# A change to a kernel

A Trainium2 kernel in Tile. Each change is traced through the code before it is run; then its result is given, and at the end why.

## The inputs

From the reference program:

~~~python
D_MODEL = 1024
BATCH = 1
SEQ = 1024
DEPTH = 1
PLE_DIM = 256
ATT_HEADS = 8
ATT_KV_HEADS = 2
HEAD_DIM = 64
ATT_WIDTH = ATT_HEADS * HEAD_DIM
KV_WIDTH = ATT_KV_HEADS * HEAD_DIM
WINDOW = 128
BLOCK_Q = 128
ROPE_THETA = 10000.0
RWKV_HEADS = 8
RWKV_HEAD = 64
RWKV_WIDTH = RWKV_HEADS * RWKV_HEAD
DECAY_LORA = 64
AAA_LORA = 64
GATE_LORA = 128
RWKV_GN_EPS = 64e-5
ATT_COLS = ATT_WIDTH + 2 * KV_WIDTH
SHIFT_COLS = 3 * RWKV_WIDTH + DECAY_LORA + AAA_LORA + GATE_LORA
GATE_COLS = 2 * D_MODEL
IN_WIDTH = ATT_COLS + SHIFT_COLS + GATE_COLS
N_GROUPS = 4
EXPERTS_PER_GROUP = 8
N_EXPERTS = N_GROUPS * EXPERTS_PER_GROUP
TOP_K = 2
D_EXPERT = 512
MOE_BLOCK = 256
NORM_EPS = 1e-6
NEG_INF = -1e30
kernel_name = "hybrid_swa_rwkv7_hiermoe_block"
~~~

The reference program's inputs, by name, type and shape:

~~~text
x: float32 [1, 1024, 1024]
p: float32 [1, 1, 1024, 256]
positions: int32 [1, 1024]
ln_mix: float32 [1, 1024]
w_in: float32 [1, 1024, 4608]
mu_shift: float32 [1, 1792]
w0: float32 [1, 512]
w_decay_up: float32 [1, 64, 512]
a0: float32 [1, 512]
w_aaa_up: float32 [1, 64, 512]
w_gate_up: float32 [1, 128, 512]
k_k: float32 [1, 512]
k_a: float32 [1, 512]
r_k: float32 [1, 512]
ln_x_w: float32 [1, 512]
ln_x_b: float32 [1, 512]
sinks: float32 [1, 8]
w_branch_att: float32 [1, 512, 1024]
w_branch_rwkv: float32 [1, 512, 1024]
w_out: float32 [1, 1024, 1024]
ln_moe: float32 [1, 1024]
w_group: float32 [1, 1024, 4]
b_group: float32 [1, 4]
w_expert: float32 [1, 1024, 32]
b_expert: float32 [1, 32]
w_gate_e: float32 [1, 32, 1024, 512]
w_up_e: float32 [1, 32, 1024, 512]
w_down_e: float32 [1, 32, 512, 1024]
ln_ple: float32 [1, 1024]
w_ple_gate: float32 [1, 1024, 1024]
w_ple_proj: float32 [1, 256, 1024]
ln_final: float32 [1024]
~~~

## The kernel

This version passes the check below. Parts that the changes do not touch are left out, as marked.

~~~python
import math
from contextlib import ExitStack, nullcontext
from itertools import chain
import concourse.bass as bass
import concourse.tile as tile
from concourse import mybir
from concourse._compat import with_exitstack
F32 = mybir.dt.float32
F32R = mybir.dt.float32r
I32 = mybir.dt.int32
U32 = mybir.dt.uint32
AF = mybir.ActivationFunctionType
ALU = mybir.AluOpType
AX = mybir.AxisListType
PSUM = bass.MemoryType.PSUM
DRAM = bass.MemoryType.DRAM
S = 1024
D = 1024
NT = 8
NE = 32
CAP = 88
KEEP = {"1": (29, 36, 36, 999), "0": (50, 999), "x": (0, 999)}
NOV = 24
NEC = 12
ROUTE_LAG = 7
F_FR, F_PR, F_CH, F_INV = 2, 1, 1, 2
DE = 512
NS = 2.0 ** 26
NEP = {"ep": 4, "eb": 5}
VEC = {}
# ... lines 31 to 33 left out
    VEC[_n] = slice(_o, _o + _c)
    _o += _c
NV = _o
CA = {}
# ... lines 38 to 42 left out
NCA = _o
CB = {}
# ... lines 45 to 49 left out
NCB = _o
def _splits(c, bits, n):
    out = []
    for _ in range(n):
        m, e = math.frexp(c)
        q = math.floor(m * (1 << bits))
        p = math.ldexp(q, e - bits)
        out.append(p)
        c -= p
    return out
class Kern:
    def __init__(self, tc, a):
        self.tc, self.nc, self.a = tc, tc.nc, a
    def mm(self, out, l, r, start=True, stop=True, skip=False):
        return self.nc.tensor.matmul(out, l, r, start=start, stop=stop, skip_group_check=skip)
    def tr(self, out, in_):
        k = in_.shape[0]
        return self.nc.tensor.transpose(out, in_, self.ident[:k, :k])
    def ptile(self, tag="w", bufs=None):
        return self.ps.tile([128, 512], F32, name="ps_" + tag, tag="py" if tag == "mm2" else tag, bufs=bufs or self.psb[tag])
    def blk(self, z, name, dt=F32):
        pool, n = self.big[z]
        return pool.tile([128, 4096], dt, name=name, tag="b" + z, bufs=n)
    def split_into(self, hi, lo, raw):
        self.nc.scalar.activation(hi, raw, AF.Copy)
        self.nc.vector.tensor_sub(lo, raw, hi.bitcast(F32))
    def split(self, raw, n, tag, bufs=2, eng=None):
        nc = self.nc
        shp = list(raw.shape)
        wh = self.wp.tile(shp, F32R, name=tag + "h", tag=tag + "h", bufs=bufs)
        wl = self.wp.tile(shp, F32R, name=tag + "l", tag=tag + "l", bufs=bufs)
        nc.scalar.activation(wh, raw, AF.Copy)
        (eng or nc.vector).tensor_tensor(wl, raw, wh.bitcast(F32), op=ALU.subtract)
        return wh, wl
    def stage_a_load(self, xp, ts):
        xs = []
        for t in ts:
            x = xp.tile([128, D], F32, name="x", bufs=8)
            self.nc.sync.dma_start(x, self.a["x"][t * 128:(t + 1) * 128, :])
            xs.append(x)
        return xs
    def stage_a(self, xp, xs, hh, hl, hf):
        nc = self.nc
        for x in xs:
# ... lines 94 to 96 left out
        sl = slice(hf * 512, hf * 512 + 512)
# ... lines 98 to 103 left out
        for k in range(8):
# ... lines 105 to 112 left out
            nc.vector.scalar_tensor_tensor(hl[k][:, sl], p, g, hh[k][:, sl].bitcast(F32),
                                           op0=ALU.mult, op1=ALU.subtract)
    def gemm_steps(self, p, wh, wl, hh, hl, hf, nk, k0=0, k1=None):
        sl = slice(hf * 512, hf * 512 + 512)
        for k in range(k0, k1 or nk):
            self.mm(p, wh[:, k, :], hh[k][:, sl], start=(k == 0), stop=False)
            self.mm(p, wh[:, k, :], hl[k][:, sl], start=False, stop=False)
            self.mm(p, wl[:, k, :], hh[k][:, sl], start=False, stop=(k == nk - 1))
            yield
    def chunk_gemm(self, wh, wl, hh, hl, hf, nk=8, tag="mm"):
        p = self.ptile(tag)
        for _ in self.gemm_steps(p, wh, wl, hh, hl, hf, nk):
            pass
        return p
    def w_cols(self, w, c0, n=128, nk=8):
        raw = self.wp.tile([128, 8, 128], F32, name="raw", tag="raw", bufs=2)
        v = raw[:, :nk, :n]
        self.nc.sync.dma_start(v, w.rearrange("(k p) n -> p k n", p=128)[:, :, c0:c0 + n])
        return v
    def w_chunks(self, w, c0, c1, nk=8):
        for c in range(c0 // 128, c1 // 128):
            wh, wl = self.split(self.w_cols(w, c * 128, nk=nk), 128, "w")
            yield c, wh, wl
    def stage_b_rwkv(self, hh, hl):
        nc = self.nc
        for c, wh, wl in self.w_chunks(self.a["w_in"], 768, 2560):
# ... lines 139 to 141 left out
            for hf in range(2):
                p = self.chunk_gemm(wh, wl, hh, hl, hf)
                t1 = self.ep.tile([128, 512], F32, name="t1", tag="ep", bufs=NEP["ep"])
# ... lines 145 to 154 left out
    def qkv_out(self, c, hf, p):
        t1 = self.ep.tile([128, 512], F32, name="t1", tag="ep", bufs=NEP["ep"])
        self.nc.scalar.activation(t1, p, AF.Copy)
        self.nc.sync.dma_start(self.qkvd[c, :, hf * 512:hf * 512 + 512], t1)
    def stage_b_qkv(self, hh, hl, c0):
        for c, wh, wl in self.w_chunks(self.a["w_in"], c0 * 128, 768):
            for hf in range(2):
                self.qkv_out(c, hf, self.chunk_gemm(wh, wl, hh, hl, hf))
    def stage_b_gates(self, hh, hl):
# ... lines 164 to 166 left out
        for c in range(20, 36):
# ... lines 168 to 172 left out
            for hf, k0, k1 in order:
# ... lines 174 to 178 left out
                t1 = self.ep.tile([128, 512], F32, name="t1", tag="ep", bufs=NEP["ep"])
# ... lines 180 to 182 left out
    def fill(self, n):
        for _ in range(n):
            next(self.filler, None)
    def rope_tables(self, pool):
        nc = self.nc
        MAGIC = 12582912.0
        n = 256
        pi = pool.tile([128, 8], I32, name="pos_i")
        nc.sync.dma_start(pi, self.a["positions"].rearrange("(t p) -> p t", p=128))
        pf = pool.tile([128, 8], F32, name="pos_f")
        nc.vector.tensor_copy(pf, pi)
        r = pool.tile([128, 8, 32], F32, name="rp_r")
        k = pool.tile([128, 8, 32], F32, name="rp_k")
        kh = pool.tile([128, 8, 32], F32, name="rp_kh")
# ... lines 197 to 216 left out
    def att_block(self, n, ap):
        nc = self.nc
        cs = self.cos_sin
        tok = slice(n * 128, n * 128 + 128)
        cos = cs[:, n, 0, :]
        def rope(p, nh, dst_add):
            v = p.rearrange("p (h s f) -> p h s f", h=nh, s=2)
            ra = ap.tile([128, 8, 2, 32], F32, name="ra", bufs=1)[:, :nh]
            rb = ap.tile([128, 8, 2, 32], F32, name="rb", bufs=1)[:, :nh]
            nc.vector.tensor_tensor(ra, v, cos[:, None, None, :].to_broadcast([128, nh, 2, 32]), op=ALU.mult)
            for s in range(2):
                nc.vector.tensor_tensor(rb[:, :, s, :], v[:, :, 1 - s, :],
                                        cs[:, n, 1 + s, None, :].to_broadcast([128, nh, 32]), op=ALU.mult)
            dst_add(ra, rb)
        qkv = ap.tile([128, 6, 128], F32, name="qkv", bufs=2)
# ... lines 232 to 235 left out
        qr = ap.tile([128, 512], F32, name="qr", bufs=1)
# ... lines 237 to 241 left out
        kr = ap.tile([128, 2, 2, 64], F32, name="kr", bufs=1)
        def kadd(ra, rb):
            f = lambda t: t.rearrange("p h s f -> p h (s f)")[:, :, None, :].to_broadcast([128, 2, 2, 64])
            nc.vector.tensor_add(kr, f(ra), f(rb))
        rope(pk[:, 0:128], 2, kadd)
        V = ap.tile([128, 128], F32, name="V", bufs=3)
# ... lines 248 to 251 left out
        qT = ap.tile([128, 4, 128], F32, name="qT", bufs=2)
# ... lines 253 to 256 left out
        kT = ap.tile([128, 2, 128], F32, name="kT", bufs=3)
# ... lines 258 to 261 left out
        sm = ap.tile([128, 4, 2, 256], F32, name="sm", bufs=1)
        mx = ap.tile([128, 8], F32, name="mx", bufs=2)
# ... lines 264 to 278 left out
        nm = ap.tile([128, 8], F32, name="nm", bufs=2)
        nc.vector.tensor_max(nm, mx, self.sinks)
        se = ap.tile([128, 8], F32, name="se", bufs=2)
# ... lines 282 to 284 left out
        den = ap.tile([128, 8], F32, name="den", bufs=2)
# ... lines 286 to 290 left out
        py = self.ptile("py")
# ... lines 292 to 294 left out
        for j in range(4):
# ... lines 296 to 300 left out
            PT = ap.tile([128, 512], F32, name="PT", bufs=2)
# ... lines 302 to 312 left out
        yT = ap.tile([128, 4, 128], F32, name="yT", bufs=1)
        nc.scalar.activation(yT.rearrange("p a b -> p (a b)"), py, AF.Copy)
        nc.sync.dma_start(self.yaT.rearrange("c p t -> p c t")[:, :, tok], yT)
    def rwkv_front(self, b, rp):
        nc = self.nc
        st = {}
        tok = slice(b * 128, b * 128 + 128)
        zr = rp.tile([128, 14, 128], F32, name="zr", bufs=1)
        nc.sync.dma_start(zr, self.zT.rearrange("c p t -> p c t")[:, :, tok])
        vs = rp.tile([128, 4, 2, 64], F32, name="vs", bufs=1)
# ... lines 323 to 327 left out
        f = lambda n: rp.tile([128, 4, 128], F32, name=n, tag="f", bufs=5)
        flat = lambda t: t.rearrange("p a b -> p (a b)")
        bc = lambda n: self.vec[:, VEC[n]][:, :, None].to_broadcast([128, 4, 128])
        xw = rp.tile([128, 128], F32, name="xw", bufs=1)
# ... lines 332 to 337 left out
        nc.scalar.activation(flat(sg), p, AF.Tanh, scale=0.5)
# ... lines 339 to 347 left out
        ex = rp.tile([128, 4, 2, 65], F32, name="ex", bufs=1)
        ei = rp.tile([128, 4, 2, 64], F32, name="ei", bufs=1)
        pv = pl.rearrange("p (a c t) -> p a c t", a=4, c=2)
        nc.scalar.activation(ex[:, :, :, 1:65], pv, AF.Exp)
        nc.scalar.activation(ei, pv, AF.Exp, scale=-1.0)
        nc.scalar.activation(ex[:, :, :, 0:1], ei[:, :, :, 63:64], AF.Copy)
        el = rp.tile([128, 4, 2, 1], F32, name="el", bufs=3)
# ... lines 355 to 360 left out
        nn = rp.tile([128, 8], F32, name="nn", bufs=2)
# ... lines 362 to 377 left out
        nc.scalar.activation(flat(na), flat(na), AF.Identity, scale=-0.5, bias=self.mhalf)
# ... lines 379 to 384 left out
        bk = rp.tile([128, 4, 2, 2, 64], F32, name="bk", bufs=1)
        stk = rp.tile([128, 4, 2, 2, 128], F32, name="stk", bufs=2)
# ... lines 387 to 400 left out
        bonus = rp.tile([128, 4, 128], F32, name="bonus", bufs=2)
        nc.vector.tensor_tensor(bonus, p.rearrange("p (a b) -> p a b", a=4), v, op=ALU.mult)
        st["bonus"] = bonus
        xg = rp.tile([128, 128], F32, name="xg", bufs=2)
# ... lines 405 to 408 left out
    def rwkv_pairs(self, b, st, rp):
        nc = self.nc
        bk, stk = st["bk"], st["stk"]
        ab = rp.tile([128, 2, 4, 128], F32, name="ab", bufs=2)
# ... lines 413 to 429 left out
        x = rp.tile([128, 2, 4, 64], F32, name="xd", tag="f", bufs=5)
        nc.vector.tensor_tensor(x, ab[:, :, :, 0:64], self.ca[:, CA["dm"]][:, None, None, :].to_broadcast([128, 2, 4, 64]),
                                op=ALU.mult)
        xc = rp.tile([128, 8, 16], F32, name="xc", bufs=1)
        nc.vector.tensor_reduce(xc, x.rearrange("p c j (q t) -> p (c j) t q", q=4), op=ALU.add, axis=AX.X)
        nc.sync.dma_start(dA.rearrange("cj p t -> p cj t"), xc)
        sa = rp.tile([64, 16, 16], F32, name="sa", bufs=1)
        nc.sync.dma_start(sa, dA.rearrange("cj (q s) t -> (cj q) s t", q=8))
        T = rp.tile([64, 2, 16, 16], F32, name="T16", bufs=1)
        tmp = rp.tile([64, 128], F32, name="sub", bufs=1)
# ... lines 440 to 449 left out
        dc = rp.tile([128, 16, 16], F32, name="dc", bufs=1)
        nc.sync.dma_start(dc, dT.rearrange("z cj p t -> p (z cj) t"))
        st["dc"] = dc
    def rwkv_tokmajor(self, b, st, rp):
# ... lines 454 to 456 left out
        for c in range(2):
# ... lines 458 to 460 left out
            t = rp.tile([128, 4, 128], F32, name="bkt", bufs=3)
# ... lines 462 to 464 left out
        svu = [rp.tile([128, 4, 2, 64], F32, name="svu", bufs=4) for _ in range(2)]
# ... lines 466 to 473 left out
    def rwkv_inverse(self, b, st, rp):
# ... lines 475 to 480 left out
        n = lambda name: rp.tile(shp, F32, name=name, tag="td", bufs=4)
# ... lines 482 to 493 left out
        for i in range(3):
# ... lines 495 to 498 left out
            x = n("x") if i < 2 else rp.tile(shp, F32, name="tt", bufs=2)
# ... lines 500 to 502 left out
    def rwkv_chunk(self, b, c, st, nxt, rp):
# ... lines 504 to 506 left out
            st["py"] = [self.ptile("py") for _ in range(2)]
# ... lines 508 to 522 left out
        zs = rp.tile([128, 4, 64], F32, name="zs", bufs=2)
# ... lines 524 to 531 left out
        if not last:
# ... lines 533 to 538 left out
            fc = rp.tile([128, 4, 1], F32, name="fc", bufs=2)
            nc.gpsimd.tensor_tensor(fc, el[:, :, c], eln, op=ALU.mult)
            tmp = rp.tile([128, 4, 64], F32, name="tmp", bufs=2)
# ... lines 542 to 549 left out
    def rwkv_out(self, b, st, rp):
        nc = self.nc
        fy = [p[:, :256].rearrange("p (a v) -> p a v", a=4) for p in st["py"]]
        g = lambda n: rp.tile([128, 4, 128], F32, name=n, tag="g", bufs=2)
        st8 = rp.tile([128, 8], F32, name="st8", bufs=2)
# ... lines 555 to 563 left out
        vr = rp.tile([128, 8], F32, name="vr", bufs=2)
# ... lines 565 to 584 left out
        st = sts[b]
# ... lines 586 to 597 left out
    def rwkv_first(self, sts, rp):
        st = sts[0] = self.rwkv_front(0, rp)
        self.rwkv_pairs(0, st, rp)
        self.rwkv_tokmajor(0, st, rp)
        self.rwkv_inverse(0, st, rp)
    def mixer_consts(self, cp):
        nc, a = self.nc, self.a
        self.ca = cp.tile([128, NCA], F32, name="ca")
        self.ident = cp.tile([128, 128], F32, name="ident")
        nc.sync.dma_start(self.ident, a["ca"][:, CA["ident"]])
        self.omu = cp.tile([128, 14], F32, name="omu")
        self.zlast = cp.tile([128, 14], F32, name="zlast")
        self.ha0 = cp.tile([128, 4], F32, name="ha0")
        self.nka = cp.tile([128, 4], F32, name="nka")
        self.omka = cp.tile([128, 4], F32, name="omka")
        self.wdw0 = cp.tile([128, 512], F32, name="wdw0")
        self.wa = cp.tile([128, 512], F32, name="wa")
        self.wg = cp.tile([128, 512], F32, name="wg")
        self.rkb = cp.tile([128, 4, 128], F32, name="rkb")
        self.sinks = cp.tile([128, 8], F32, name="sinks")
        self.sm = cp.tile([128, 4, 64], F32, name="s_master")
        self.one = cp.tile([128, 1], F32, name="one")
        nc.vector.memset(self.one, 1.0)
        self.mhalf = cp.tile([128, 1], F32, name="mhalf")
# ... lines 622 to 637 left out
    def common(self, ctx):
        nc, tc = self.nc, self.tc
        gp = ctx.enter_context(tc.tile_pool(name="glob", bufs=1))
        self.gp = gp
        self.vec = gp.tile([128, NV], F32, name="vec")
        nc.sync.dma_start(self.vec, self.a["vec"])
        self.eps6 = gp.tile([128, 1], F32, name="eps6")
        nc.vector.memset(self.eps6, 1e-6)
        self.epsg = gp.tile([128, 1], F32, name="epsg")
        nc.vector.memset(self.epsg, 64e-5)
        dp = ctx.enter_context(tc.tile_pool(name="dram", bufs=1, space=DRAM))
        self.zT = dp.tile([14, 128, S], F32, name="zT")
        self.qkvd = dp.tile([6, 128, S], F32, name="qkvd")
        self.dA = [dp.tile([8, 128, 16], F32, name=f"dA{i}") for i in range(2)]
        self.dT = [dp.tile([2, 8, 128, 16], F32, name=f"dT{i}") for i in range(2)]
        self.gT = dp.tile([16, 128, S], F32, name="gT")
        self.yaT = dp.tile([4, 128, S], F32, name="yaT")
        self.yrT = dp.tile([4, 128, S], F32, name="yrT")
        self.mA = dp.tile([8, 128, S], F32, name="mA")
        self.x2d = dp.tile([S, D], F32, name="x2d")
        self.h2d = dp.tile([S, D], F32, name="h2d")
        self.yb = dp.tile([2 * S, D], F32, name="yb")
        self.ovt = dp.tile([NOV * CAP, 4], F32, name="ovt")
        self.ps = ctx.enter_context(tc.tile_pool(name="ps", bufs=1, space=PSUM))
        self.psb = {"mm": 2, "w": 2, "c": 2, "py": 2, "mm2": 2}
    def mixer(self):
        tc, nc = self.tc, self.nc
        R = dict(side="right")
        self.c_w = ExitStack()
        self.wp = self.c_w.enter_context(tc.tile_pool(name="wp", bufs=1, **R))
        self.ep = self.c_w.enter_context(tc.tile_pool(name="ep", bufs=1, **R))
        c_m = ExitStack()
        self.mixer_consts(c_m.enter_context(tc.tile_pool(name="mc", bufs=1, **R)))
        hb = [self.blk("0", f"h{i}", F32R) for i in range(4)]
        hh, hl = ([hb[k // 4 * 2 + i][:, (k % 4) * S:(k % 4 + 1) * S] for k in range(8)] for i in range(2))
        with tc.tile_pool(name="xp", bufs=1) as xp:
# ... lines 674 to 683 left out
        with tc.tile_pool(name="qk", bufs=1) as ap:
            self.stage_b_qkv(hh, hl, 2)
            self.cos_sin = ap.tile([128, 8, 3, 32], F32, name="cos_sin")
# ... lines 687 to 691 left out
        with tc.tile_pool(name="rp", bufs=1) as rp:
# ... lines 693 to 699 left out
    def lazy(f):
        yield from f()
    def load_y(self, z, src, name, pool):
        hi, lo = self.blk(z, name + "h", F32R), self.blk(z, name + "l", F32R)
        y = tuple([t[:, c * S:c * S + S] for c in range(4)] for t in (hi, lo))
        for h in range(2):
            for c in range(4):
                sl = slice(c * S + h * 512, c * S + h * 512 + 512)
                t = pool.tile([128, 512], F32, name="ysp", tag="ep", bufs=NEP[pool.name])
                self.nc.sync.dma_start(t, src[c, :, h * 512:h * 512 + 512])
                self.split_into(hi[:, sl], lo[:, sl], t)
            yield y
    def branch_w(self, name, c2):
        raw = self.wp.tile([128, 4, 256], F32, name="raw", tag="raw", bufs=2)
        self.nc.sync.dma_start(raw, self.a[name].rearrange("(k p) n -> p k n", p=128)[:, :, c2 * 256:c2 * 256 + 256])
        return self.split(raw, 256, "w")
    def branch(self, name, y, br, emit, tags, pool, w=None):
# ... lines 717 to 719 left out
        for c2 in range(4):
            (wh, wl), w = w, self.branch_w(name, c2 + 1) if c2 < 3 else None
            for i in range(2):
                c = 2 * c2 + i
                cs = slice(i * 128, i * 128 + 128)
                for h in range(2):
                    g = pool.tile([128, 512], F32, name="g", tag="ep", bufs=NEP[pool.name])
# ... lines 727 to 731 left out
    def branch_a(self):
        for y in self.load_y("0", self.yaT, "ya", self.ep):
            pass
        def emit(c, h, g, p):
            self.nc.vector.tensor_tensor(g, g, p, op=ALU.mult)
            self.nc.sync.dma_start(self.mA[c, :, h * 512:h * 512 + 512], g)
        yield from self.branch("w_branch_att", y, 0, emit, ("mm",), self.ep)
    def branch_b(self, eb):
        ly = self.load_y("1", self.yrT, "yb", eb)
        next(ly)
        for _ in self.filler:
# ... lines 743 to 747 left out
        def emit(c, h, g, p):
            ma = self.ep.tile([128, 512], F32, name="ma", tag="ep", bufs=NEP["ep"])
            nc.sync.dma_start(ma, self.mA[c, :, h * 512:h * 512 + 512])
            nc.vector.tensor_tensor(g, g, p, op=ALU.mult)
            nc.vector.tensor_add(g, g, ma)
            for q in range(2):
                sl = slice(c * 256, c * 256 + 256)
                self.split_into(self.mhi[2 * h + q][:, sl], self.mlo[2 * h + q][:, sl], g[:, q * 256:q * 256 + 256])
        for _ in self.branch("w_branch_rwkv", y, 1, emit, ("mm", "c"), eb):
            pass
    def load_wo(self):
        v = self.a["w_out"].rearrange("(k p) n -> p k n", p=128)
        w = []
        for n, z in enumerate("02"):
            lo, hi = self.blk(z, f"wol{n}", F32R), self.blk(z, f"woh{n}", F32R)
            for k in range(0, 8, 2):
                sl = slice(k * 512, k * 512 + 1024)
                raw = self.wp.tile([128, 2, 512], F32, name="raw", tag="raw", bufs=2)
                self.nc.sync.dma_start(raw, v[:, k:k + 2, n * 512:n * 512 + 512])
                self.split_into(hi[:, sl], lo[:, sl], raw.rearrange("p k n -> p (k n)"))
            w.append([[t[:, k * 512:k * 512 + 512] for k in range(8)] for t in (hi, lo)])
        return w
    def mean_sq(self, pool, x, tag):
        jk = pool.tile([128, D], F32, name="jk", tag="jk", bufs=1)
        m = pool.tile([128, 1], F32, name=tag + "m", tag=tag + "m", bufs=4)
        self.nc.scalar.activation(jk, x, AF.Square, accum_out=m)
        return m
    def rsqrt1(self, pool, m, tag, f=1.0):
        V = self.nc.vector
        r = pool.tile([128, 1], F32, name=tag + "r", tag=tag + "r", bufs=2)
        s = pool.tile([128, 1], F32, name=tag + "s", tag=tag + "s", bufs=2)
# ... lines 779 to 787 left out
    def rsqrt(self, pool, m, tag, bufs=2):
        nc = self.nc
        shp = list(m.shape)
        r = pool.tile(shp, F32, name=tag + "r", tag=tag + "r", bufs=bufs)
        s = pool.tile(shp, F32, name=tag + "s", tag=tag + "s", bufs=bufs)
# ... lines 793 to 795 left out
        for _ in range(3):
# ... lines 797 to 800 left out
    def w_out(self, pool, w, rt):
        nc, a = self.nc, self.a
        tags = ("mm", "c")
        self.logits = self.ptile("py")
        sq = [pool.tile([128, 2], F32, name=f"x2q{i}") for i in range(NT)]
        xs = [[None, None] for _ in range(NT)]
        side = []
        def run():
            for g in list(side):
                if next(g, None) is None:
                    side.remove(g)
        for s in range(2 * NT):
            n, i = s // NT, s % NT
            (wh, wl), tok, sl = w[n], slice(i * 128, i * 128 + 128), slice(n * 512, n * 512 + 512)
            x = xs[i][n] = pool.tile([128, 512], F32, name="x2", bufs=10)
# ... lines 816 to 825 left out
            jk = pool.tile([128, 512], F32, name="jk", tag="h2", bufs=3)
# ... lines 827 to 832 left out
    def route_consts(self, pool, keep):
        nc, a = self.nc, self.a
        self.cb = pool.tile([128, NCB], F32, name="cb")
        nc.sync.dma_start(self.cb, a["cb"])
        self.lnm = pool.tile([128, D], F32, name="lnm")
        nc.sync.dma_start(self.lnm, a["ln_moe"][None, :].to_broadcast([128, D]))
        self.wr = pool.tile([128, 8, 36], F32, name="wr")
# ... lines 840 to 843 left out
        self.br = pool.tile([128, 36], F32, name="br")
        nc.sync.dma_start(self.br[:, 0:4], a["b_group"][None, :].to_broadcast([128, 4]))
        nc.sync.dma_start(self.br[:, 4:36], a["b_expert"][None, :].to_broadcast([128, 32]))
        self.M = keep.tile([128, NT, 2, 32], F32, name="M")
        self.pk = keep.tile([128, NT, 2], F32, name="pk")
        self.C = pool.tile([128, NT + 1, 32], F32, name="C")
        nc.vector.memset(self.C[:, 0], 0.0)
        self.val = keep.tile([128, NT, 2, 4], F32, name="val")
        nc.vector.memset(self.val, 0.0)
        tok = self.cb[:, CB["tok"]]
# ... lines 854 to 856 left out
        self.jrow = keep.tile([128, NOV], F32, name="jrow")
        nc.vector.tensor_copy(self.jrow, self.cb[:, CB["jrow"]])
        self.slots = self.ptile("py")
    def route_norm(self, pool, i, xs, sq):
        nc, V = self.nc, self.nc.vector
        m = pool.tile([128, 1], F32, name="rmm", bufs=2)
        V.tensor_add(m, sq[:, 0:1], sq[:, 1:2])
        r = self.rsqrt1(pool, m, "rm")
        for n in range(2):
            sl = slice(n * 512, n * 512 + 512)
            h = pool.tile([128, 512], F32, name="h2", tag="h2", bufs=3)
            nc.scalar.activation(h, xs[n], AF.Copy, scale=r)
            nc.gpsimd.tensor_tensor(h, h, self.lnm[:, sl], op=ALU.mult)
            nc.sync.dma_start(self.h2d[i * 128:i * 128 + 128, sl], h)
        return r
    def route_logits(self, pool, rt, i, x, r, q):
# ... lines 873 to 877 left out
        hT = pool.tile([128, 4, 128], F32, name="h2T", bufs=2)
# ... lines 879 to 888 left out
    def route_tile(self, rt, i, r, pl):
        nc, V, cb = self.nc, self.nc.vector, self.cb
        cnt = [0]
        def t(*shape):
            cnt[0] += 1
            return rt.tile([128] + list(shape), F32, name=f"ro{cnt[0]}", bufs=2)
        L = t(36)
        V.scalar_tensor_tensor(L, pl, r, self.br, op0=ALU.mult, op1=ALU.add)
        def first_max(oh, src, n):
            mx, v, vm = t(1), t(n), t(1)
            V.tensor_reduce(mx, src, op=ALU.max, axis=AX.X)
            V.scalar_tensor_tensor(v, src, mx, cb[:, CB[f"desc{n}"]], op0=ALU.is_equal, op1=ALU.mult)
            V.tensor_reduce(vm, v, op=ALU.max, axis=AX.X)
            V.tensor_scalar(oh, v, vm, None, op0=ALU.is_equal)
            return mx
        G, EL = L[:, 0:4], L[:, 4:36].rearrange("p (g e) -> p g e", g=4)
# ... lines 905 to 915 left out
        M = self.M[:, i]
# ... lines 917 to 920 left out
        for _ in range(ROUTE_LAG):
# ... lines 922 to 943 left out
        for k in range(2):
            so = rt.tile([128, CAP], F32, name="so", bufs=3)
# ... lines 946 to 948 left out
    def route(self, pool, keep):
        nc, V, cb = self.nc, self.nc.vector, self.cb
        cnt = [0]
        def t(*shape):
            cnt[0] += 1
            return pool.tile([128] + list(shape), F32, name=f"rf{cnt[0]}")
        BIG = 1e6
        tt, tmp = t(96)[:CAP], t(64)[:CAP]
        self.gidx0 = keep.tile([128, 3], I32, name="gidx0")[:CAP]
        V.tensor_scalar(self.gidx0, self.slots[:CAP, 32:35], -1.0, 0.0, op0=ALU.add, op1=ALU.max)
        V.tensor_copy(tt, self.slots[:CAP, :96])
        idx = keep.tile([128, 64], I32, name="idx")[:CAP]
# ... lines 961 to 963 left out
        self.sw = keep.tile([128, 32], F32, name="sw")[:CAP]
# ... lines 965 to 971 left out
        self.nb = keep.tile([128, 32], F32, name="nb")
        V.tensor_reduce(self.nb, cmp, op=ALU.add, axis=AX.X)
        V.tensor_reduce(n, self.nb, op=ALU.add, axis=AX.X)
        self.nover = keep.tile([128, 1], I32, name="nover")
        V.tensor_copy(self.nover, n)
    def overflow_tables(self, mo, ov):
        V = self.nc.vector
        self.ej = ov.tile([128, NOV], I32, name="ej")
        self.ovi = ov.tile([128, 2 * NT], I32, name="ovi")
        nt = [0, None]
        def t(*shape):
            n = math.prod(shape)
            if nt[1] is None or nt[0] + n > D:
                nt[:] = 0, mo.tile([128, D], F32, name="ovt", tag="y", bufs=3)
            v = nt[1][:, nt[0]:nt[0] + n]
            nt[0] += n
            return v.rearrange("p (a b) -> p a b", a=shape[0]) if len(shape) == 2 else v
        BIG = 1e6
# ... lines 990 to 1010 left out
    def xt(self, mo, n):
        return mo.tile([128, 1024], F32R, name=n, tag=n, bufs=2)
    def gather(self, xg, gidx):
        self.nc.gpsimd.indirect_dma_start(out=xg, out_offset=None, in_=self.h2d[:, :],
                                          in_offset=bass.IndirectOffsetOnAxis(ap=gidx, axis=0),
                                          bounds_check=S - 1, oob_is_err=False)
    def expert_rows(self, mo, xg):
        nc = self.nc
        xh = self.xt(mo, "xh")[:, :8 * CAP].rearrange("p (k t) -> p k t", k=8)
        xl = self.xt(mo, "xl")[:, :8 * CAP].rearrange("p (k t) -> p k t", k=8)
        for q in range(2):
            p = self.ptile("c")
            for k in range(4):
                c = (4 * q + k) * 128
                self.tr(p[:, k * CAP:(k + 1) * CAP], xg[:, c:c + 128])
            f = lambda t: t[:, 4 * q:4 * q + 4, :].rearrange("p a b -> p (a b)")
            p = p[:, :4 * CAP]
            nc.scalar.activation(f(xh), p, AF.Copy)
            nc.vector.tensor_sub(f(xl), p, f(xh).bitcast(F32))
        return xh, xl
    def expert_raw(self, w, z):
        n = w.shape[1]
        raw = self.blk(z, "mraw").rearrange("p (k n) -> p k n", n=n)
        v = w.rearrange("(k p) n -> p k n", p=128)
        h = v.shape[1] // 2
        for q in range(2):
            self.rawdma = self.nc.sync.dma_start(raw[:, q * h:q * h + h, :], v[:, q * h:q * h + h, :])
        return [raw]
    def pieces(self, mo, raw, n):
        nc = self.nc
        st = 1024 // n
        src = (r[:, k0:k0 + st, :] for r in raw for k0 in range(0, r.shape[1], st))
        for k0, r in enumerate(src):
            wh = mo.tile([128, st, n], F32R, name="wh", tag="mwh", bufs=3)
            wl = mo.tile([128, st, n], F32R, name="wl", tag="mwl", bufs=3)
            nc.scalar.activation(wh, r, AF.Copy)
            self.wlins = nc.vector.tensor_sub(wl, r, wh.bitcast(F32))
            for i in range(st):
                yield k0 * st + i, wh[:, i, :], wl[:, i, :]
    def expert_in(self, mo, x, w):
        xh, xl = x
        p = self.ptile("mm")[:CAP]
        for k, wh, wl in self.pieces(mo, w, DE):
            self.mm(p, xh[:, k, :], wh, start=(k == 0), stop=False)
            self.mm(p, xh[:, k, :], wl, start=False, stop=False)
            self.mm(p, xl[:, k, :], wh, start=False, stop=(k == 7))
        return p
    def expert_gate(self, mo, x, w):
        p = self.expert_in(mo, x, w)
        sg = mo.tile([CAP, DE], F32, name="sg", bufs=2)
        self.nc.scalar.activation(sg, p, AF.Silu)
        return sg
    def expert_up(self, mo, x, w, sg):
        p = self.expert_in(mo, x, w)
        self.nc.vector.tensor_tensor(sg, sg, p, op=ALU.mult)
    def expert_down(self, mo, sg, w, sidx, sw):
        nc = self.nc
        p = self.ptile("w")
        for k in range(4):
            self.tr(p[:, k * CAP:(k + 1) * CAP], sg[:, k * 128:(k + 1) * 128])
        p = p[:, :4 * CAP]
        hh = mo.tile([128, 4, CAP], F32R, name="hh", bufs=2)
        hl = mo.tile([128, 4, CAP], F32R, name="hl", bufs=2)
        fl = lambda t: t.rearrange("p a b -> p (a b)")
        nc.scalar.activation(fl(hh), p, AF.Copy)
        nc.vector.tensor_sub(fl(hl), p, fl(hh).bitcast(F32))
        pd = [self.ptile("py")[:CAP] for _ in range(2)]
        for k, wh, wl in self.pieces(mo, w, D):
            for n in range(2):
                sl = slice(n * 512, n * 512 + 512)
                self.mm(pd[n], hh[:, k, :], wh[:, sl], start=(k == 0), stop=False)
                self.mm(pd[n], hh[:, k, :], wl[:, sl], start=False, stop=False)
                self.mm(pd[n], hl[:, k, :], wh[:, sl], start=False, stop=(k == 3))
        y = mo.tile([128, D], F32, name="y", tag="y", bufs=3)[:CAP]
        nc.scalar.activation(y[:, 0:512], pd[0], AF.Copy, scale=sw)
        nc.vector.tensor_scalar(y[:, 512:1024], pd[1], sw, None, op0=ALU.mult)
        nc.gpsimd.indirect_dma_start(out=self.yb[:, :], out_offset=bass.IndirectOffsetOnAxis(ap=sidx, axis=0),
                                     in_=y, in_offset=None, bounds_check=2 * S - 1, oob_is_err=False)
    def overflow(self, mo, ov):
        nc, tc, a = self.nc, self.tc, self.a
        val = self.val.rearrange("p t k q -> p (t k) q")
        nov = nc.values_load(self.nover[0:1, 0:1], min_val=0, max_val=NOV - 1)
        with tc.If(nov > 0):
            self.overflow_tables(mo, ov)
            xg = mo.tile([128, D], F32, name="ovxg", tag="y", bufs=3)[:CAP]
            nc.vector.memset(xg, 0.0)
            init = mo.tile([CAP, NOV, 4], F32, name="ovinit", tag="y", bufs=3)
            nc.vector.memset(init, 1e6)
            nc.sync.dma_start(self.ovt.rearrange("(j p) q -> p j q", p=CAP), init)
            for i in range(2 * NT):
                nc.gpsimd.indirect_dma_start(
                    out=self.ovt[:, :], out_offset=bass.IndirectOffsetOnAxis(ap=self.ovi[:, i:i + 1], axis=0),
                    in_=val[:, i, :], in_offset=None, bounds_check=NOV * CAP - 1, oob_is_err=False)
            with tc.For_i(0, nov) as j:
                tab = ov.tile([CAP, 4], F32, name="ovtab")
                nc.sync.dma_start(tab, self.ovt[bass.ds(j * CAP, CAP), :])
                ti = ov.tile([CAP, 4], I32, name="ovti")
                nc.vector.tensor_scalar(ti, tab, -1.0, None, op0=ALU.add)
                ev = nc.sync.value_load(self.ej[0:1, bass.ds(j, 1)], min_val=0, max_val=NE - 1)
                def raw(n):
                    w = a[n][bass.ds(ev, 1)].rearrange("a k n -> (a k) n")
                    v = w.rearrange("(k p) n -> p k n", p=128)
                    st = 1024 // v.shape[2]
                    for k in range(0, v.shape[1], st):
                        t = mo.tile([128, 1024], F32, name="ovraw", tag="y", bufs=3).rearrange("p (k n) -> p k n", k=st)
                        nc.sync.dma_start(t, v[:, k:k + st, :])
                        yield t
                self.gather(xg, ti[:, 1:2])
                x = self.expert_rows(mo, xg)
                sg = self.expert_gate(mo, x, raw("w_gate_e"))
                self.expert_up(mo, x, raw("w_up_e"), sg)
                self.expert_down(mo, sg, raw("w_down_e"), ti[:, 0:1], tab[:, 2:3])
    def moe(self, mo, keep):
        nc, tc, a = self.nc, self.tc, self.a
        wg, wu, wd = (a[n] for n in ("w_gate_e", "w_up_e", "w_down_e"))
        order = [wg[0]]
        for e in range(NE):
            order += [wu[e]] + ([wg[e + 1]] if e + 1 < NE else []) + [wd[e]]
        raws = [(self.expert_raw(w, z), z) for w, z in zip(order, "1110000x")]
        n, free = [8, 0], {"0": 0, "1": 0, "x": 0}
        def raw():
            r, z = raws.pop(0)
            n[1] += 1
            if n[1] > KEEP[z][free[z]]:
                free[z] += 1
            elif n[0] < len(order):
                raws.append((self.expert_raw(order[n[0]], z), z))
                n[0] += 1
            return r
        ple = self.ple_in()
        last = [0]
        def step(e):
            if free["1"] > 0 and (last[0] < 1 or e >= last[0] + 3) and (free["1"] > 2 or last[0] == 0):
                if last[0] == 0:
                    last[0] = e
                next(ple, None)
        xgs = [t[:CAP] for t in self.xgs]
        def gath(e):
            if e < NE:
                self.gather(xgs[e % 3], (self.gidx0 if e < 3 else self.gidx)[:, e:e + 1])
        for e in range(3):
            gath(e)
        with tc.tile_pool(name="ov", bufs=1) as ov:
            self.overflow(mo, ov)
        x = self.expert_rows(mo, xgs[0])
        gath(3)
        sg = self.expert_gate(mo, x, raw())
        for e in range(NE):
            self.expert_up(mo, x, raw(), sg)
            step(e)
            if e + 1 < NE:
                x = self.expert_rows(mo, xgs[(e + 1) % 3])
                gath(e + 4)
                nsg = self.expert_gate(mo, x, raw())
            self.expert_down(mo, sg, raw(), self.sidx[:, e:e + 1], self.sw[:, e:e + 1])
            sg = nsg
            if e % 3 == 0:
                step(e)
        for _ in ple:
            pass
    def ple_in(self):
        nc, a = self.nc, self.a
        raw = self.blk("1", "ppr")
        wr, pr = raw[:, 0:2048].rearrange("p (k n) -> p k n", k=2), raw[:, 2048:4096].rearrange("p (t n) -> p t n", t=8)
        nc.sync.dma_start(wr, a["w_ple_proj"].rearrange("(k p) n -> p k n", p=128))
        nc.sync.dma_start(pr, a["p"].rearrange("(t p) n -> p t n", p=128))
        yield
        wb, pb = self.blk("1", "wpp", F32R), self.blk("1", "pT", F32R)
        hi, lo, th, tl = (t[:, i * 2048:i * 2048 + 2048] for t in (wb, pb) for i in range(2))
        for k in range(2):
            sl = slice(k * D, k * D + D)
            self.split_into(hi[:, sl], lo[:, sl], wr[:, k, :])
        yield
        for hf in range(2):
            for k in range(2):
# ... lines 1186 to 1188 left out
                sl = slice(k * S + hf * 512, k * S + hf * 512 + 512)
                nc.scalar.activation(th[:, sl], p, AF.Copy)
                nc.vector.tensor_sub(tl[:, sl], p, th[:, sl].bitcast(F32))
            yield
        self.ple = th, tl, hi, lo
        self.pps = []
        for i in range(NT):
            if i % 4 == 0:
                ob = self.blk("10"[i // 4], "ppo")
            self.pps.append(ob[:, i % 4 * D:i % 4 * D + D])
            for n in range(2):
                self.ple_proj(i, n)
                yield
    def ple_proj(self, i, n):
        th, tl, wh, wl = self.ple
        p = self.ptile("c")
        for k in range(2):
            t = slice(k * S + i * 128, k * S + i * 128 + 128)
            w = slice(k * D + n * 512, k * D + n * 512 + 512)
            self.mm(p, th[:, t], wh[:, w], start=(k == 0), stop=False)
            self.mm(p, th[:, t], wl[:, w], start=False, stop=False)
            self.mm(p, tl[:, t], wh[:, w], start=False, stop=(k == 1))
        self.nc.scalar.activation(self.pps[i][:, n * 512:n * 512 + 512], p, AF.Copy, scale=0.5)
    def tail_x(self, pool, mo, i):
        nc = self.nc
        tok = slice(i * 128, i * 128 + 128)
        m = pool.tile([128, 2], F32, name="rpm2", bufs=3)
        x = self.xgs[i % 6] if i % 6 < 3 else mo.tile([128, D], F32, name="x3", tag="mwh", bufs=3)
        nc.sync.dma_start(x, self.x2d[tok, :])
        for q in range(2):
            sl = slice(q * 512, q * 512 + 512)
            y = mo.tile([128, 2, 512], F32, name="yin", tag="mwl", bufs=3)
            nc.sync.dma_start(y, self.yb.rearrange("(t k) d -> t k d", k=2)[tok, :, sl])
            for k in range(2):
                nc.vector.tensor_add(x[:, sl], x[:, sl], y[:, k])
            nc.scalar.activation(y[:, 0], x[:, sl], AF.Square, accum_out=m[:, q:q + 1])
        return x, m
    def tail_front(self, pool, mo, x, m):
        nc = self.nc
        th, tl = self.xt(mo, "xh"), self.xt(mo, "xl")
        for q in range(2):
            sl = slice(q * 512, q * 512 + 512)
            p = self.ptile("w")
            for k in range(4):
                c = (4 * q + k) * 128
                self.tr(p[:, k * 128:(k + 1) * 128], x[:, c:c + 128])
            nc.scalar.activation(th[:, sl], p, AF.Copy)
            nc.vector.tensor_sub(tl[:, sl], p, th[:, sl].bitcast(F32))
        ms = pool.tile([128, 1], F32, name="rpm", bufs=2)
        nc.vector.tensor_add(ms, m[:, 0:1], m[:, 1:2])
        return x, th, tl, self.rsqrt1(pool, ms, "rp", 4.0)
    def tail_back(self, pool, mo, i, lnf, xt, pp, out):
        nc = self.nc
        tok = slice(i * 128, i * 128 + 128)
        x, th, tl, r = xt
        last = i == NT - 1
        m = pool.tile([128, 3], F32, name="rfm2", bufs=2)
# ... lines 1246 to 1248 left out
        for n, (c0, w, tag) in enumerate(parts):
            sl = slice(c0, c0 + w)
            p = self.ptile(tag)[:, :w]
            for j, (k, wh, wl) in enumerate(self.pg):
                ks = slice(k * 128, k * 128 + 128)
                self.mm(p, th[:, ks], wh[:, sl], start=(j == 0), stop=False)
                self.mm(p, th[:, ks], wl[:, sl], start=False, stop=False)
                self.mm(p, tl[:, ks], wh[:, sl], start=False, stop=(j == 7))
            sg = mo.tile([128, 512], F32, name="psg", tag="sg", bufs=2)[:, :w]
            nc.scalar.activation(sg, p, AF.Tanh, scale=r)
            nc.vector.scalar_tensor_tensor(sg, sg, 1.0, pp[:, sl], op0=ALU.add, op1=ALU.mult)
            nc.vector.tensor_add(x[:, sl], x[:, sl], sg)
            nc.scalar.activation(sg, x[:, sl], AF.Square, accum_out=m[:, n:n + 1])
            if last:
                (nc.gpsimd if n == 2 else nc.vector).tensor_tensor(x[:, sl], x[:, sl], lnf[:, sl], op=ALU.mult)
            if n == 1:
                ms = pool.tile([128, 1], F32, name="rfm", bufs=2)
# ... lines 1266 to 1268 left out
        if last:
            nc.vector.scalar_tensor_tensor(ms, m[:, 2:3], NS / D, ms, op0=ALU.mult, op1=ALU.add)
        r = self.rsqrt1(pool, ms, "rf", None if last else 1.0)
        if last:
            nc.scalar.activation(x[:, :512], x[:, :512], AF.Copy, scale=r)
            nc.vector.tensor_scalar(x[:, 512:], x[:, 512:], r, None, op0=ALU.mult)
            for sl in (slice(0, 512), slice(512, D)):
                nc.sync.dma_start(out[tok, sl], x[:, sl])
        else:
            nc.vector.scalar_tensor_tensor(x, x, r, lnf, op0=ALU.mult, op1=ALU.mult)
            nc.sync.dma_start(out[tok, :], x)
    def load_pg(self, mo):
        nc = self.nc
        v = self.a["w_ple_gate"].rearrange("(k p) n -> p k n", p=128)
        self.pg = []
        raws = {}
        st = self.blk("x", "pgr")
        KS = range(8)
        def load(n):
            raws[n] = st[:, n % 4 * D:n % 4 * D + D]
            nc.sync.dma_start(raws[n], v[:, KS[n], :])
        with self.tc.issue_after(self.rawdma.ins):
            for n in range(4):
                load(n)
        for n, k in enumerate(KS):
            if n % 4 == 0:
                hi, lo = (self.blk("10"[n // 4], f"pg{c}{k}", F32R) for c in "hl")
            sl = slice(n % 4 * D, n % 4 * D + D)
            g = self.vec[:, VEC["ln_ple"]][:, k:k + 1]
            nc.scalar.activation(hi[:, sl], raws[n], AF.Copy, scale=g)
            with self.tc.issue_after(self.wlins.ins):
                nc.vector.scalar_tensor_tensor(lo[:, sl], raws[n], g, hi[:, sl].bitcast(F32),
                                               op0=ALU.mult, op1=ALU.subtract)
            if n < 4:
                load(n + 4)
            self.pg.append((k, hi[:, sl], lo[:, sl]))
    def tail(self, pool, mo, out):
        nc, a = self.nc, self.a
        self.load_pg(mo)
        lnf = mo.tile([128, D], F32, name="lnf", tag="y", bufs=3)
        xs = {0: self.tail_x(pool, mo, 0)}
        nc.sync.dma_start(lnf, a["ln_final"][None, :].to_broadcast([128, D]))
        fr = {0: self.tail_front(pool, mo, *xs.pop(0))}
        xs[1] = self.tail_x(pool, mo, 1)
        for i in range(NT):
            if i + 2 < NT:
                xs[i + 2] = self.tail_x(pool, mo, i + 2)
            if i + 1 < NT:
                fr[i + 1] = self.tail_front(pool, mo, *xs.pop(i + 1))
            self.tail_back(pool, mo, i, lnf, fr.pop(i), self.pps[i], out)
    def run(self, out):
        tc = self.tc
        with ExitStack() as ctx:
            self.common(ctx)
            self.big = {"0": (ctx.enter_context(tc.tile_pool(name="big0", bufs=1, side="right")), 4)}
            self.mixer()
            self.post_mixer(out)
    def post_mixer(self, out):
        tc, nc = self.tc, self.nc
        with ExitStack() as ctx:
            keep = ctx.enter_context(tc.tile_pool(name="keep", bufs=1))
            self.big["1"] = (ctx.enter_context(tc.tile_pool(name="big1", bufs=1)), 3)
            with tc.tile_pool(name="big2", bufs=1) as b2:
                self.big["2"] = (b2, 3)
                with tc.tile_pool(name="eb", bufs=1) as eb:
# ... lines 1334 to 1337 left out
                rt = c_rt.enter_context(tc.tile_pool(name="rt", bufs=1, side="right"))
                self.route_consts(rt, keep)
                self.ident = keep.tile([128, 128], F32, name="identk")
                nc.vector.tensor_copy(self.ident, self.cb[:, CB["ident"]])
                with tc.tile_pool(name="op", bufs=1, side="right") as op:
                    self.w_out(op, w, rt)
            self.big["x"] = ctx.enter_context(tc.tile_pool(name="bigx", bufs=1)), 1
            xp = ctx.enter_context(tc.tile_pool(name="xgp", bufs=1))
            self.xgs = [xp.tile([128, D], F32, name=f"xg{i}") for i in range(3)]
            with tc.tile_pool(name="ro", bufs=1, side="right") as ro:
                self.route(ro, keep)
            c_rt.close()
            mo = ctx.enter_context(tc.tile_pool(name="mo", bufs=1, side="right"))
            self.moe(mo, keep)
            with tc.tile_pool(name="tail", bufs=1) as tp:
# ... lines 1353 to 1368 left out
    same = (p[:, None] // 64) == (p[None] // 64)
# ... lines 1370 to 1405 left out
INS = ["x", "p", "positions", "vec", "ca", "cb", "w_in", "w0", "w_decay_up", "w_aaa_up", "w_gate_up", "sinks",
       "w_branch_att", "w_branch_rwkv", "w_out", "ln_moe", "w_group", "b_group", "w_expert", "b_expert",
       "w_gate_e", "w_up_e", "w_down_e", "w_ple_gate", "w_ple_proj", "ln_final"]
def hybrid_layer_kernel(tc, a, out):
    Kern(tc, a).run(out)
def kernel(**inputs):
# ... lines 1412 to 1417 left out
    aps = {n: nc.dram_tensor(f"in_{n}_dram", h[n].shape, mybir.dt.from_np(h[n].dtype), kind="ExternalInput").ap()
           for n in INS}
    out = nc.dram_tensor("out_0_dram", (1, S, D), F32, kind="ExternalOutput").ap()
# ... lines 1421 to 1425 left out
~~~

## The check

Each version is built for the chip and then run in the instruction-level simulator with its race detector on. The run must end, and the outputs must be finite and agree with the reference within bounds. A version can fail by a data race, a semaphore race, a deadlock, NaN or inf, wrong values, a read of memory that it has not written, or a refusal by the build. The simulator fills memory that was never written with NaN and refuses most reads of bytes that still belong to an earlier tile. Tile gives a tile its slot at its first write; tiles of one tag take their slots in the order in which the code first writes them, while other ready work may be reordered; a deadlock over slots is found when the kernel is built.

## Change 1, to the kernel above

~~~diff
--- before.py
+++ after.py
@@ -1044,7 +1044,7 @@
             wh = mo.tile([128, st, n], F32R, name="wh", tag="mwh", bufs=3)
             wl = mo.tile([128, st, n], F32R, name="wl", tag="mwl", bufs=3)
             nc.scalar.activation(wh, r, AF.Copy)
-            self.wlins = nc.vector.tensor_sub(wl, r, wh.bitcast(F32))
+            nc.vector.tensor_sub(wl, r, wh.bitcast(F32))
             for i in range(st):
                 yield k0 * st + i, wh[:, i, :], wl[:, i, :]
     def expert_in(self, mo, x, w):
@@ -1126,12 +1126,14 @@
         order = [wg[0]]
         for e in range(NE):
             order += [wu[e]] + ([wg[e + 1]] if e + 1 < NE else []) + [wd[e]]
-        raws = [(self.expert_raw(w, z), z) for w, z in zip(order, "1110000x")]
-        n, free = [8, 0], {"0": 0, "1": 0, "x": 0}
+        raws = [(self.expert_raw(w, z), z) for w, z in zip(order[:3] + order[4:9], "1110000x")]
+        n, free = [9, 0], {"0": 0, "1": 0, "x": 0}
         def raw():
             r, z = raws.pop(0)
             n[1] += 1
-            if n[1] > KEEP[z][free[z]]:
+            if not z:
+                pass
+            elif n[1] > KEEP[z][free[z]]:
                 free[z] += 1
             elif n[0] < len(order):
                 raws.append((self.expert_raw(order[n[0]], z), z))
@@ -1150,6 +1152,10 @@
                 self.gather(xgs[e % 3], (self.gidx0 if e < 3 else self.gidx)[:, e:e + 1])
         for e in range(3):
             gath(e)
+        late = [mo.tile([128, 1, D], F32, name="lraw", tag=t, bufs=b) for t, b in (("y", 3), ("y", 3), ("y", 3), ("xh", 2))]
+        for k, t in enumerate(late):
+            nc.gpsimd.dma_start(t[:, 0, :], order[3][k * 128:k * 128 + 128, :])
+        raws.insert(3, (late, None))
         with tc.tile_pool(name="ov", bufs=1) as ov:
             self.overflow(mo, ov)
         x = self.expert_rows(mo, xgs[0])
@@ -1213,12 +1219,13 @@
         nc = self.nc
         tok = slice(i * 128, i * 128 + 128)
         m = pool.tile([128, 2], F32, name="rpm2", bufs=3)
-        x = self.xgs[i % 6] if i % 6 < 3 else mo.tile([128, D], F32, name="x3", tag="mwh", bufs=3)
-        nc.sync.dma_start(x, self.x2d[tok, :])
+        x = self.xgs[i % 6 - 3] if i % 6 >= 3 else mo.tile([128, D], F32, name="x3", tag="mwh", bufs=3)
+        with self.tc.issue_after(self.yin.ins) if i else nullcontext():
+            nc.sync.dma_start(x, self.x2d[tok, :])
         for q in range(2):
             sl = slice(q * 512, q * 512 + 512)
             y = mo.tile([128, 2, 512], F32, name="yin", tag="mwl", bufs=3)
-            nc.sync.dma_start(y, self.yb.rearrange("(t k) d -> t k d", k=2)[tok, :, sl])
+            self.yin = nc.sync.dma_start(y, self.yb.rearrange("(t k) d -> t k d", k=2)[tok, :, sl])
             for k in range(2):
                 nc.vector.tensor_add(x[:, sl], x[:, sl], y[:, k])
             nc.scalar.activation(y[:, 0], x[:, sl], AF.Square, accum_out=m[:, q:q + 1])
@@ -1281,32 +1288,30 @@
         nc = self.nc
         v = self.a["w_ple_gate"].rearrange("(k p) n -> p k n", p=128)
         self.pg = []
-        raws = {}
         st = self.blk("x", "pgr")
-        KS = range(8)
-        def load(n):
-            raws[n] = st[:, n % 4 * D:n % 4 * D + D]
-            nc.sync.dma_start(raws[n], v[:, KS[n], :])
-        with self.tc.issue_after(self.rawdma.ins):
-            for n in range(4):
-                load(n)
-        for n, k in enumerate(KS):
-            if n % 4 == 0:
-                hi, lo = (self.blk("10"[n // 4], f"pg{c}{k}", F32R) for c in "hl")
-            sl = slice(n % 4 * D, n % 4 * D + D)
-            g = self.vec[:, VEC["ln_ple"]][:, k:k + 1]
-            nc.scalar.activation(hi[:, sl], raws[n], AF.Copy, scale=g)
-            with self.tc.issue_after(self.wlins.ins):
-                nc.vector.scalar_tensor_tensor(lo[:, sl], raws[n], g, hi[:, sl].bitcast(F32),
+        raws = [st[:, n * D:n * D + D] for n in range(4)] + self.xgs + [mo.tile([128, D], F32, name="pgr7", tag="y", bufs=3)]
+        prev = self.rawdma
+        for k0, k1 in ((0, 6), (6, 8)):
+            with self.tc.issue_after(prev.ins):
+                for k in range(k0, k1):
+                    nc.sync.dma_start(raws[k], v[:, k, :])
+            for k in range(k0, k1):
+                if k % 4 == 0:
+                    hi, lo = (self.blk("10"[k // 4], f"pg{c}{k}", F32R) for c in "hl")
+                sl = slice(k % 4 * D, k % 4 * D + D)
+                g = self.vec[:, VEC["ln_ple"]][:, k:k + 1]
+                nc.scalar.activation(hi[:, sl], raws[k], AF.Copy, scale=g)
+                nc.vector.scalar_tensor_tensor(lo[:, sl], raws[k], g, hi[:, sl].bitcast(F32),
                                                op0=ALU.mult, op1=ALU.subtract)
-            if n < 4:
-                load(n + 4)
-            self.pg.append((k, hi[:, sl], lo[:, sl]))
+                self.pg.append((k, hi[:, sl], lo[:, sl]))
+            prev = yield
     def tail(self, pool, mo, out):
         nc, a = self.nc, self.a
-        self.load_pg(mo)
+        pg = self.load_pg(mo)
+        next(pg)
         lnf = mo.tile([128, D], F32, name="lnf", tag="y", bufs=3)
         xs = {0: self.tail_x(pool, mo, 0)}
+        pg.send(self.yin)
         nc.sync.dma_start(lnf, a["ln_final"][None, :].to_broadcast([128, D]))
         fr = {0: self.tail_front(pool, mo, *xs.pop(0))}
         xs[1] = self.tail_x(pool, mo, 1)
~~~

### Trace

1. The hunks, in order.
- `pieces`: `self.wlins` is no longer kept; the `tensor_sub` into `wl` stays.
- `moe`, prefetch: the eight block loads take `order[:3] + order[4:9]`, the counter `n[0]` starts at 9, and `raw()` skips the refill when `z` is None.
- `moe`, before `overflow`: four new tiles `lraw` of [128, 1, 1024] fp32 in pool `mo`, three of tag "y" (bufs 3) and one of tag "xh" (bufs 2). GpSimd DMAs fill them from `order[3]`, and they enter `raws` at index 3.
- `tail_x`: the choice of `x` swaps (tag "mwh" for i%6 < 3, `xgs` otherwise), the x load is queued after the previous `yin` load, and `self.yin` is kept.
- `load_pg`: becomes a generator in two batches, k = 0..5 and k = 6..7; the raw rows lie in `st` (0..3), `xgs` (4..6) and a new "y" tile `pgr7`. The `issue_after(self.wlins.ins)` edge goes.
- `tail`: `next(pg)`, then `tail_x(0)`, then `pg.send(self.yin)`.

2. Weight order. `order` is wg0, wu0, wg1, wd0, wu1, wg2, wd1, and so on, 1 + 31·3 + 2 = 96 entries. So `order[3]` is wd0, of shape [512, 1024]. After the insert, `raws` is wg0, wu0, wg1, late, `order[4..8]`, and refills continue from `order[9]`. Calls 1 to 4 of `raw()` serve gate 0, up 0, gate 1 and down 0, so the order matches. In `pieces` with n = D, `st` = 1 and each late tile yields one slice, k = 0..3, from rows k·128 to k·128+128 of wd0. That equals the `(k p) n -> p k n` split. The DMA is fp32 to fp32 from DRAM into SBUF, legal on the GpSimd queue.

3. How long are the late tiles live? They are first written by `nc.gpsimd.dma_start(t[:, 0, :], ...)`, before `self.overflow(mo, ov)`, and take their slots there. Their only readers are the `activation` and `tensor_sub` in `pieces`, called from `expert_down` at e = 0, after the overflow block. Tag "y" has three slots, and late[0], late[1], late[2] take all three. Tag "xh" has two slots; late[3] takes one.

4. Who else asks for "y" in that interval? Inside `with tc.If(nov > 0):` the code calls `overflow_tables`, whose helper allocates `mo.tile([128, D], F32, name="ovt", tag="y", bufs=3)`; the lines that use it are left out. The printed lines suffice: `xg = mo.tile(..., name="ovxg", tag="y", bufs=3)` is written at once by `nc.vector.memset(xg, 0.0)`, then `init` (tag "y") by `memset(init, 1e6)`, then the `ovraw` tiles and the `y` of `expert_down` within the loop. Each needs a "y" slot. In write order the tag runs late0, late1, late2, then the overflow tiles. The fourth tile can have a slot only when one of the late tiles is released.

5. Can a late tile be released before the block? Release needs its readers in `pieces` of down 0 to finish. Those readers write `wh` and `wl` of tags "mwh" and "mwl", three slots each. The code writes tiles of these tags first inside the block, through `expert_gate(mo, x, raw("w_gate_e"))`, then for gate 0, up 0 and gate 1, and only then for down 0. Tiles of one tag are first written in code order, so the pieces of down 0 come after the pieces inside the block. An `If` block is also scheduled as one unit, not interleaved with outside work. The chain is: `memset(xg)` waits for a "y" slot; the slot waits for the pieces of down 0; those wait behind the in-block pieces; the in-block matmuls that free "mwh" slots need `expert_rows` of `xg`, which needs the gather into `xg`, which needs the slot. The in-block gate has four pieces against three slots, so the fourth cannot be written until such a matmul has run. The cycle is closed.

6. Does the value of `nov` matter? The body is traced and given slots at build time whether or not `nov > 0` at run time. The cycle lies in the traced program, so it is met on every schedule.

7. Tag "xh", a second suspicion. With late[3] in one slot, one remains. Inside the block `expert_rows` uses one `xh` tile and its readers are inside the block. Afterwards xh(0) takes the free slot, is read by gate 0 and up 0, and is released. xh(1) then takes it for gate 1. Down 0 reads late[3] and frees it. Down 0 needs neither a further `xh` tile nor up 1, so this tag alone would resolve. Both tile kinds hold 4096 bytes per partition.

8. Tag "y" outside the block. In `expert_down` at e = 0, `y` is first written after the four pieces are read, so late0 is free by then. Without the overflow block this would hold.

9. Refill count. One call in 96 no longer refills, and nine weights are prefetched instead of eight; 87 remain. Call 4 pops late. The frees of "1" (after calls 29, 36, 36), of "0" (after 50) and of "x" still occur, as `n[1]` counts every call. The "x" entry is now popped at call 9 and freed at once, since `KEEP["x"][0]` is 0. Five frees and one skip leave 90 calls that may refill, enough for 87.

10. `load_pg` and the tail. `next(pg)` runs batch (0, 6) to the `yield`; `send` sets `prev`, runs batch (6, 8) and stops at the second `yield`, so no StopIteration is raised. Rows 4 and 5 overwrite `xgs[0]`, `xgs[1]` after the last experts' transposes, tracked on the same tiles. `xgs[0]` is next written by `tail_x(3)`, after its readers at k = 4. `pgr7` is first written in batch two, `lnf` after it: two of three "y" slots. Tail x tiles 0, 1, 2 fill the three "mwh" slots; tiles 6 and 7 are issued at i = 4 and 5, after tiles 0 and 1 were stored. `self.pg` holds eight entries before `tail_back`. The dropped `wlins` edge was a NoSync ordering edge, and no use of the name remains in the printed lines.

11. Weighing. Indices, shapes and the tail hold. The one fault is certain: three live late tiles occupy every "y" slot while the overflow block needs one, and their readers come after that block. No data access is reached first, since slot deadlocks are found when the kernel is built. The forecast is a deadlock over the "y" slots, found at build.

Verdict before the run: it deadlocks (chance of passing: 4 in 100).

### Result

The version deadlocked.

~~~text
DeadlockException: Deadlock detected!
Tile mraw_9872 (needed by I-9873, InstDMACopy from kernel.py::1037) is waiting for a slot of tag 'b1' of pool 'big1' (bufs=3); all of that tag's slots are held by mraw_9505, mraw_9508, mraw_9511.
Tile mraw_10085 (needed by I-10086, InstDMACopy from kernel.py::1037) is waiting for a slot of tag 'b0' of pool 'big0' (bufs=4); all of that tag's slots are held by mraw_9514, mraw_9517, mraw_9520, mraw_9523.
Tile ovt_9566 (needed by I-9563, BassTileConditionalBlock from kernel.py::1093) is waiting for a slot of tag 'y' of pool 'mo' (bufs=3); all of that tag's slots are held by lraw_9538, lraw_9539, lraw_9540.
If the tiles on a line above must be live at the same time, raise bufs= for their tag or give some of them another tag.
  line 1426, in kernel: with tile.TileContext(nc) as tc:
~~~

## Trying a fix

Steps 3 to 6 found this fault: lraw_9538, lraw_9539 and lraw_9540 hold tag 'y', bufs=3, so ovt_9566, needed by conditional block I-9563, cannot be placed. Tags b1 and b0 wait behind it. The four loads must follow `self.overflow(mo, ov)` and precede `expert_rows`.

~~~diff
--- before.py
+++ after.py
@@ -1153,10 +1153,10 @@
         for e in range(3):
             gath(e)
+        with tc.tile_pool(name="ov", bufs=1) as ov:
+            self.overflow(mo, ov)
         late = [mo.tile([128, 1, D], F32, name="lraw", tag=t, bufs=b) for t, b in (("y", 3), ("y", 3), ("y", 3), ("xh", 2))]
         for k, t in enumerate(late):
             nc.gpsimd.dma_start(t[:, 0, :], order[3][k * 128:k * 128 + 128, :])
         raws.insert(3, (late, None))
-        with tc.tile_pool(name="ov", bufs=1) as ov:
-            self.overflow(mo, ov)
         x = self.expert_rows(mo, xgs[0])
         gath(3)
~~~

The overflow tiles now take and release their slots first. Down 0 reads all three late "y" tiles before its own `y` is written, and one "xh" slot serves experts 0 and 1 meanwhile. The insert still precedes every call of `raw()`, and no space is added. The remaining risk is a second fault in the tail or in `load_pg`, whose new edges and reused `xgs` tiles were never reached; their slot counts look closed, so passing is likely. Chance of passing: 86 in 100.

The patched version passed the check.

The pass confirms that moving the lines breaks the slot cycle, and it shows no second fault in the simulator; the patched version was not run on a chip. It cures the fault and gives up the early place of the four loads, ahead of the overflow block. "must follow" and "precede `expert_rows`" is too strong: a tag of their own, if space allows, could keep the early place, and only the `raw()` that fetches down 0 needs the tiles.

## Why change 1 failed

A slot is taken at its tile's first write and stays taken until the tile's last use, and a `tc.If` body is placed as one unit that needs its own slots at build time. The taking at first write is the check's slot rule; the message shows the late tiles still holding their slots and the conditional block waiting for one. Before the change no "y" tile was written ahead of `overflow`, so the block found three free slots. The change wrote three "y" tiles ahead of it, and their readers, the pieces of down 0, come after it in the code.

On a chip. The build stops while the instructions are being ordered, so no program exists and nothing reaches a chip.

The trace in hindsight. Steps 3 and 4 decided it, and both hold. The waiting tile is `ovt`, whose writers in `overflow_tables` are left out; step 4 said so and argued from `ovxg`, which the message does not name. The message puts the wait on the block as a unit, so it does not show the "mwh" chain of step 5 separately. Step 6 is settled: the build stops whatever `nov` is. The patched version keeps the "xh" tile, now written after the block, and passes, which bears out what step 7 says of the part after the block. The trace named no second fault, and the run showed none.

To carry over. When a change adds prefetch tiles under an existing tag, count the tiles live between their first write and last read against `bufs`, including those allocated inside a `tc.If` block in that span, since the block needs its slots at build time.
